# A change to a kernel

A Trainium2 kernel in raw Bass. Each change is traced through the code before it is run; then its result is given, and at the end why.

## The inputs

From the reference program:

~~~python
D_MODEL = 1024
BATCH = 1
SEQ = 128
DEPTH = 2
DEC_BATCH = 1
DEC_SEQ = 1024
PAST_LEN = 256
F32 = jnp.float32
GRID_W = 64
EPS = 1e-6
D_FF = 4 * D_MODEL
MIX_WIDTH = D_MODEL
N_EVEN = (DEPTH + 1) // 2
N_ODD = DEPTH // 2
N_DIR = 2
ATT_HEADS = 8
ATT_KV_HEADS = 2
HEAD_DIM = 64
ATT_WIDTH = ATT_HEADS * HEAD_DIM
ATT_KV_WIDTH = ATT_KV_HEADS * HEAD_DIM
ATT_GROUP = ATT_HEADS // ATT_KV_HEADS
ROPE_THETA = 10000.0
ROPE_PAIRS_PER_AXIS = HEAD_DIM // 4
Q_BLOCK = 128
MLSTM_HEADS = 4
MLSTM_HD = 128
MLSTM_WIDTH = MLSTM_HEADS * MLSTM_HD
MLSTM_CHUNK = 128
M_INIT = -1e30
LRU_WIDTH = 512
LRU_BLOCKS = 8
LRU_BD = LRU_WIDTH // LRU_BLOCKS
LRU_C = 8.0
CONV_W = 4
CONV_LEFT = 2
GLA_HEADS = 4
GLA_DK = 64
GLA_DV = 128
GLA_KW = GLA_HEADS * GLA_DK
GLA_WIDTH = GLA_HEADS * GLA_DV
GLA_RANK = 16
GLA_TAU = 16.0
GLA_CHUNK = 64
EVEN_SIZES = (ATT_WIDTH, ATT_KV_WIDTH, ATT_KV_WIDTH, MLSTM_WIDTH, MLSTM_WIDTH, MLSTM_WIDTH, MLSTM_WIDTH, N_DIR * MLSTM_HEADS, N_DIR * MLSTM_HEADS)
~~~

The reference program's inputs, by name, type and shape:

~~~text
x_prompt: float32 [1, 128, 1024]
x_sample: float32 [1, 1024, 1024]
cache_attn_k: float32 [1, 1, 2, 256, 64]
cache_attn_v: float32 [1, 1, 2, 256, 64]
state_mlstm_C: float32 [1, 1, 2, 4, 128, 128]
state_mlstm_n: float32 [1, 1, 2, 4, 128]
state_mlstm_m: float32 [1, 1, 2, 4]
state_lru_h: float32 [1, 1, 2, 512]
state_gla_S: float32 [1, 1, 2, 4, 64, 128]
c: float32 [1, 1024]
c_ctx: float32 [1024]
ada_w: float32 [2, 1024, 6144]
ada_b: float32 [2, 6144]
norm_mix_pre: float32 [2, 1024]
norm_mix_post: float32 [2, 1024]
norm_ffn_pre: float32 [2, 1024]
norm_ffn_post: float32 [2, 1024]
w_out: float32 [2, 1024, 1024]
ffn_w1: float32 [2, 1024, 4096]
ffn_w2: float32 [2, 4096, 1024]
w_in_even: float32 [1, 1024, 2832]
attn_q_norm: float32 [1, 64]
attn_k_norm: float32 [1, 64]
mlstm_i_bias: float32 [1, 2, 4]
mlstm_f_bias: float32 [1, 2, 4]
mlstm_norm: float32 [1, 512]
w_in_odd: float32 [1, 1024, 2592]
lru_conv_w: float32 [1, 4, 512]
lru_conv_b: float32 [1, 512]
lru_w_r: float32 [1, 2, 8, 64, 64]
lru_b_r: float32 [1, 2, 512]
lru_w_i: float32 [1, 2, 8, 64, 64]
lru_b_i: float32 [1, 2, 512]
lru_lambda: float32 [1, 2, 512]
gla_w_lr: float32 [1, 2, 16, 256]
gla_b_lr: float32 [1, 2, 256]
gla_norm: float32 [1, 512]
~~~

## The kernel

This version passes the check below. Parts that the changes do not touch are left out, as marked.

~~~python
from contextlib import ExitStack
import numpy as np
import concourse.bass as bass
from concourse import mybir
F32 = mybir.dt.float32
F32R = mybir.dt.float32r
ALU = mybir.AluOpType
ACT = mybir.ActivationFunctionType
AX = mybir.AxisListType
ds = bass.ds
P = 128
D = 1024
KD = D // P
SAMPLE_TILES, TILES = 8, 9
T = TILES * P
CTX = 8
# ... lines 17 to 22 left out
MH, MD = 4, 128
GH, GK, GV = 4, 64, 128
# ... lines 25 to 31 stand in the diff
NG = FF // FG
TB = 384
# ... lines 34 to 46 left out
    def link(self, ins):
        self.mark(ins)
        self.sync()
def trunk(nc, A):
    st = ExitStack()
    with st:
        slab = st.enter_context(nc.sbuf_tensor("slab", [P, 212800 // 4], F32))
        K = 1024
        SBUF0 = 16512
        CONST, AT0, WT0, RAW0, SCR0, END = 0, 14 * K, 86 * K, 154 * K, 170 * K, 170 * K + 38 * K - 230
        class Region:
            def __init__(self, start, end):
                self.at, self.end = start, end
            def __call__(self, name, shape, dt=F32):
                n = 4 * int(np.prod(shape[1:]))
                t = nc.alloc_sbuf_tensor_at(name, shape, dt, offset=SBUF0 + self.at)
                self.at += (n + 31) // 32 * 32
                assert self.at <= self.end, (name, self.at, self.end)
                return t
        sem = lambda name: st.enter_context(nc.semaphore(name))
        STAGE_SEMS = [36, 30, 15]
        stage_sets = [[sem(f"stage{b}_{n}") for n in range(STAGE_SEMS[b])] for b in range(3)]
        class Stage:
            def __init__(self, which, first=0):
                self.set = stage_sets[which][first:]
                self.names = {}
            def __call__(self, name):
                self.names[name] = self.set[len(self.names)]
                return self.names[name]
        psum = st.enter_context(nc.psum_tensor("psum", [P, 8, 512], F32))
# ... lines 77 to 88 left out
        gate_row_at = (const.at + 31) // 32 * 32
        gate_row = const("gate_row", [P, 2, D])
        relu_t = Region(gate_row_at, AT0)("relu_t", [P, 3, TB])
        AT = Region(AT0, WT0)("AT", [P, 2, KD, T], F32R)
# ... lines 93 to 98 left out
        ATf = AT[:].bitcast(F32)
# ... lines 100 to 102 left out
        sem_of = Stage(0)
# ... lines 104 to 119 left out
        def next_stage(eng, name, clear=()):
            barrier(eng, name)
            eng.drain()
            for which in clear:
                for s in stage_sets[which]:
                    nc.gpsimd.sem_clear(s)
# ... lines 126 to 145 left out
        COLUMNS = [(0, 512 * n) for n in range(4)] + [(1, 5120), (1, 5632)]
# ... lines 147 to 154 left out
        def col_load(sp, n):
            l, at = COLUMNS[n]
# ... lines 157 to 180 left out
        def col_keep(dve, n):
            l, at = COLUMNS[n]
# ... lines 183 to 190 left out
        def slot_source(q):
            l, at = (0, 2048 + 512 * q) if q < 8 else (1, 512 * (q - 8))
# ... lines 193 to 195 left out
        def ada_load(sp, q, h):
            l, at = slot_source(q)
# ... lines 198 to 214 left out
        def ada_products(pe, q):
# ... lines 216 to 218 left out
            for who in range(2):
                for m in range(4):
                    at = 256 + 2 * m + who
                    mm = nc.tensor.matmul(psum[:, 6 + s, at:at + 1], ada_acc[:, s, who, m * P:(m + 1) * P], ones[:, 0:1], start=True, stop=True)
            mm.then_inc(ada_sum[s], 1)
        def ada_keep(dve, q):
            l, at = slot_source(q)
# ... lines 226 to 254 left out
        def staged(eng, first, second, chain=None, per=0):
# ... lines 256 to 271 left out
        xs = [x_all, nc.dram_tensor("x_1", [TILES, P, D], F32, kind="Internal").ap(), nc.dram_tensor("x_2", [TILES, P, D], F32, kind="Internal").ap(),
              nc.dram_tensor("x_3", [TILES, P, D], F32, kind="Internal").ap(), A["y_all"]]
# ... lines 274 to 305 left out
        def norm_tensor(pe):
            B = norm_mix
# ... lines 308 to 338 left out
        def norm_scalar(act, chain):
            nc.scalar.preload_act_table_set("natural_log_exp_and_others")
            B = norm_mix
# ... lines 342 to 350 left out
            def keep(t):
                b, n = norm_unit(t)
                act.wait_ge(proj_sum[b], n + 1)
                if n:
                    act.wait_ge(proj_out[b], 16 * n)
                nc.scalar.activation(stage[b][:, :], psum[:, b, :], ACT.Copy).then_inc(proj_kept[b], 1)
# ... lines 357 to 371 left out
        def norm_vector(dve, chain):
            B = norm_mix
# ... lines 374 to 411 left out
        def gate_vector(dve, l, sub, diag=None, part=range(4)):
            diag = diag or (diag_mix, diag_ffn)[sub]
            for u in part:
                n = 4 * (2 * l + sub) + u
                if u >= 2:
                    dve.wait_ge(row_sum, n - 1)
                for k in range(4):
                    ins = nc.vector.tensor_scalar(diag[:, u % 2, k, :], ident[:, :], post_scale[:, l, sub, 4 * (u % 2) + k, u // 2:u // 2 + 1], None, ALU.mult)
                ins.then_inc(diag_ready, 1)
        def gate_tensor(pe, l, sub, diag=None, part=range(4), bank=6):
            diag = diag or (diag_mix, diag_ffn)[sub]
            for u in part:
                n = 4 * (2 * l + sub) + u
                pe.wait_ge(diag_ready, n + 1)
                if n >= 2:
                    pe.wait_ge(row_kept, n - 1)
                nc.tensor.matmul(psum[:, bank + u % 2, :], ones[:, :], diag[:, u % 2, :, :].rearrange("p k n -> p (k n)"), start=True, stop=True).then_inc(row_sum, 1)
        def gate_scalar(act, l, sub, part=range(4), bank=6):
            for u in part:
                n = 4 * (2 * l + sub) + u
                act.wait_ge(row_sum, n + 1)
                nc.scalar.activation(gate_row[:, u // 2, (u % 2) * 512:(u % 2 + 1) * 512], psum[:, bank + u % 2, :], ACT.Copy).then_inc(row_kept, 1)
        w_in = sem("w_in")
        w_high = sem("w_high")
        w_low = sem("w_low")
# ... lines 437 to 449 left out
        def load_group(sp, g):
            src, width = group_source(g)
            if g:
                sp.wait_ge(w_low, g)
            sp.dma_start(RAW[:, 0:KD * width].rearrange("p (k n) -> p k n", k=KD), src).then_inc(w_in, 16)
        def split_high(act, g, part=(0, 1)):
# ... lines 456 to 463 left out
        def split_low(pool, g, parts=1):
# ... lines 465 to 471 left out
            ins.then_inc(w_low, 1)
        proj_sum = [sem(f"proj_sum{s}") for s in range(3)]
        proj_kept = [sem(f"proj_kept{s}") for s in range(3)]
        proj_out = [sem(f"proj_out{s}") for s in range(3)]
        stage = [Region(at, end)(f"stage{n}", [P, 512]) for n, (at, end) in enumerate(
            ((WT0 + 64 * K, RAW0), (WT0 + 66 * K, RAW0), (gate_row_at + 8 * K, AT0)))]
        feat = [nc.dram_tensor("feat_even", [TILES, P, 2832], F32, kind="Internal").ap(),
# ... lines 479 to 485 stand in the diff
                return kind, 3, P
            return kind, max(1, width // P), min(P, width)
        def uses_before(l, c):
            return sum(group_shape(ll, cc)[1] for ll in range(LAYERS) for cc in range(N_GROUPS) if (ll, cc) < (l, c))
        def units(c, l=0):
            return 3 * group_shape(l, c)[1]
        def units_before(c):
            return sum(units(cc, 1) for cc in range(1, c))
# ... lines 494 to 510 left out
        def proj_unit(pe, l, c, i, s):
            kind, iters, feats = group_shape(l, c)
            g, width = 8 * l + c, GROUPS[l][c][1]
            for k in range(KD):
                for n, (a, b) in enumerate(PASSES):
                    first, last = k == 0 and n == 0, k == KD - 1 and n == 2
                    if kind == "T":
                        rows_ = slice(i * TB + s * P, i * TB + (s + 1) * P) if isinstance(i, int) else ds(i * TB + s * P, P)
                        mm = nc.tensor.matmul(psum[:, s, 0:width], AT[:, a, k, rows_], wt(g, b, width)[:, k, :], start=first, stop=last)
                    else:
                        cols_ = slice(i * P, i * P + feats) if isinstance(i, int) else ds(i * P, feats) if iters > 1 else slice(0, feats)
                        mm = nc.tensor.matmul(psum[0:feats, s, 0:TB], wt(g, a, width)[:, k, cols_], AT[:, b, k, s * TB:(s + 1) * TB], start=first, stop=last)
            mm.then_inc(proj_sum[s], 1)
        def proj_tensor(pe, l):
            for c in range(1, N_GROUPS):
                kind, iters, feats = group_shape(l, c)
                base = uses_before(l, c)
                pe.wait_ge(w_low, 8 * l + c + 1)
                for u in range(units(c, l)):
# ... lines 530 to 535 stand in the diff
                        continue
                    for q in products_at(c, u):
                        ada_products(pe, q)
# ... lines 539 to 544 stand in the diff
                if q:
                    ada_keep(dve, q - 1)
            ada_keep(dve, SLOTS - 1)
        def proj_scalar(act, chain, l):
            if l:
                lru_rate_scalar(act, chain)
            for c in range(1, N_GROUPS):
# ... lines 552 to 556 left out
                w = width if kind == "T" else TB
                def evacuate(i, s):
                    act.wait_ge(proj_sum[s], i + (base + 1))
                    act.wait_ge(proj_out[s], 16 * i + 16 * base)
                    nc.scalar.activation(stage[s][0:feats, 0:w], psum[0:feats, s, 0:w], ACT.Copy, scale=scale).then_inc(proj_kept[s], 1)
                for u in range(units(c, l)):
# ... lines 563 to 572 stand in the diff
                    sp.wait_ge(at_low[s], (5, 4)[s])
                for q, h in ((0, 0), (0, 1), (1, 0), (1, 1)):
                    ada_load(sp, q, h)
            for c in range(1, N_GROUPS):
                kind, iters, feats = group_shape(l, c)
                g, (c0, width, _), base = 8 * l + c, GROUPS[l][c], uses_before(l, c)
                if l == 0 and c + 2 < 6:
                    load_group(sp, g + 2)
                def out(i, s):
                    sp.wait_ge(proj_kept[s], i + (base + 1))
                    if kind == "T":
                        sp.dma_start(feat[l][ds(i * 3 + s, 1), :, c0:c0 + width].rearrange("a p n -> (a p) n"), stage[s][:, 0:width]).then_inc(proj_out[s], 16)
                    else:
                        sp.dma_start(featT[l][ds(i + FIRST_F[l][c], 1), 0:feats, s * TB:(s + 1) * TB].rearrange("a p n -> (a p) n"),
                                     stage[s][0:feats, 0:TB]).then_inc(proj_out[s], 16)
# ... lines 588 to 596 stand in the diff
                        for n in range(N_FIRST, N_FIRST + 2):
# ... lines 598 to 602 left out
            for s in range(3):
                sp.wait_ge(proj_out[s], 16 * uses_before(l, N_GROUPS))
# ... lines 605 to 712 left out
        def w_raw(g):
            at = 2048 * ((g + 1) % 2)
# ... lines 715 to 1111 left out
        def mlp_scalar(act, l):
            def keep(p, g, dst):
                act.wait_ge(f_done, step_nth(p, g))
                nc.scalar.activation(in_blocks(dst), both_banks(x_bank(g)), ACT.Copy).then_inc(x_kept, 1)
# ... lines 1116 to 1569 left out
        KEYS = PAST + SAMPLE_TILES * P
# ... lines 1571 to 1619 left out
        sem_of = Stage(1)
# ... lines 1621 to 1767 left out
        sem_of = Stage(0)
# ... lines 1769 to 1804 left out
        def mlqk_sync(sp):
            def chunk_load(v):
                s = v % 2
                for d in range(2):
                    tile = passing(v)[d]
                    if v >= 2:
                        sp.wait_ge(u_sum, nth(d, v - 2) + 1)
                    sp.dma_start(ml_k[s][d][:].rearrange("p h n -> p (h n)"), feat[0][tile, :, 1296:1808]).then_inc(ml_in[s][d], 16)
                    sp.dma_start(ml_q[s][d][:, :, :], featT[0][:, :, tile * P:(tile + 1) * P].rearrange("h p t -> p h t")).then_inc(ml_in[s][d], 16)
                    sp.dma_start(ml_wi[s][d][:].rearrange("p h n -> p (h n)"), wi_rows[d][tile:tile + 1, :].to_broadcast([P, 512])).then_inc(ml_in[s][d], 16)
                    sp.dma_start(ml_v[s][d][:, :, 0:MD], feat[0][tile, :, 1808:2320].rearrange("p (h n) -> p h n", h=4)).then_inc(ml_in[s][d], 16)
# ... lines 1816 to 2129 left out
        def att_tensor(pe):
# ... lines 2131 to 2155 left out
            def turned_scores(n, kt):
# ... lines 2157 to 2165 left out
                at = KEYS if t == CTX else kt * P
# ... lines 2167 to 2352 left out
        sem_of = Stage(1)
# ... lines 2354 to 2375 left out
        def out_sync(sp, l):
            B = norm_mix
# ... lines 2378 to 2403 left out
        def out_tensor(pe, l):
            B = norm_mix
# ... lines 2406 to 2464 left out
        def out_scalar(act, chain, l):
            B = norm_mix
# ... lines 2467 to 2563 left out
        def out_vector(dve, chain, l):
            B = norm_mix
# ... lines 2566 to 2640 left out
        LT = CX + P
# ... lines 2642 to 2648 stand in the diff
        l_g = l_xp[:, 2:LT + 2]
# ... lines 2650 to 2665 left out
        lru_out = nc.dram_tensor("lru_out", [4, P, T], F32, kind="Internal").ap()
        sem_of = Stage(0)
# ... lines 2668 to 2670 left out
        l_sum, l_gate, l_a_ready, l_sig, l_tanh, l_w_ready, l_sqrt = (sem_of(n) for n in ("l_sum", "l_gate", "l_a_ready", "l_sig", "l_tanh", "l_w_ready", "l_sqrt"))
        l_inner, l_gelu_tanh, l_gelu = (sem_of(n) for n in ("l_inner", "l_gelu_tanh", "l_gelu"))
# ... lines 2673 to 2680 stand in the diff
            sp.dma_start(l_conv[:, :, :], A["lru_conv"]).then_inc(l_const_in, 16)
            sp.dma_start(l_h0[:, :, :], A["lru_h0"]).then_inc(l_const_in, 16)
        def lru_x_load(sp, c):
# ... lines 2684 to 2687 left out
            if c >= 2:
                sp.wait_ge(l_gelu, c - 1)
            for u in (c, c + 4, c + 8):
                sp.wait_ge(proj_out[u % 3], 16 * (unit_nth(u) + 1))
            for part in range(2):
                tok_, pad = TOK[part], SPARE[part]
                sp.dma_start(l_xp[:, pad.start + 2:pad.stop + 2], featT[1][c][:, tok_]).then_inc(l_x_in, 16)
        def lru_mat_load(sp, c):
            if c:
                sp.wait_ge(l_sum, 4 * c)
            else:
                sp.wait_ge(l_clear, 1)
            sp.dma_start(l_mat[:, :, :], A["lru_mat"][c]).then_inc(l_mat_in, 16)
        def lru_gate_load(sp, c):
            sp.wait_ge(l_conv_ready, min(c + 2, 4))
            for s in range(3):
                sp.wait_ge(proj_out[s], 16 * (uses_before(1, 1) + c + 1))
            for part in range(2):
                tok_, pad = TOK[part], SPARE[part]
                sp.dma_start(l_g[:, pad], featT[1][c + 4][:, tok_]).then_inc(l_g_in, 16)
        def lru_store(sp, c):
            sp.wait_ge(l_out_ready, c + 1)
            for part in range(2):
# ... lines 2711 to 2726 stand in the diff
            sp.dma_start(A["new_h"], l_last[:, :, :]).then_inc(l_states_out, 16)
            sp.wait_ge(l_stored, 128)
            sp.wait_ge(l_states_out, 16)
        def lru_gate(pe, n, g):
            c, d = n // 2, n % 2
            pe.wait_ge(l_mat_in, 16 * (c + 1))
            pe.wait_ge(l_conv_ready, c + 1)
            if 2 * n + g:
                pe.wait_ge(l_gate, 2 * n + g)
            for b in range(3):
# ... lines 2737 to 2755 stand in the diff
                nc.scalar.activation(dst[:].rearrange("p (b n) -> p b n", b=3), psum[:, 3:6, 0:W3], ACT.Exp, scale=-1.0,
                                     bias=l_bias[:, c:c + 1, 2 * d + g]).then_inc(l_gate, 1)
                act.wait_ge(l_gate, 2 * n + g + 1)
            if k == 0:
                nc.scalar.preload_act_table_set("natural_log_exp_and_others")
# ... lines 2761 to 2771 left out
            elif k == 2:
                if n:
                    act.wait_ge(l_u, n)
# ... lines 2775 to 2789 left out
        def lru_vector(dve, chain):
# ... lines 2791 to 2814 left out
            def tile_out(c):
# ... lines 2816 to 2821 left out
                dve.wait_ge(l_gelu, c + 1)
# ... lines 2823 to 2836 left out
            for n in range(ROUNDS):
# ... lines 2838 to 2849 left out
                if d:
                    dve.wait_ge(l_gelu_tanh, c + 1)
                    nc.vector.scalar_tensor_tensor(l_t[:, :], l_t[:, :], 1.0, l_g, ALU.add, ALU.mult).then_inc(l_gelu, 1)
                dve.wait_ge(l_sqrt, n + 1)
                nc.vector.tensor_tensor(l_w[:, :], l_i[:, :], l_w[:, :], ALU.mult).then_inc(l_u, 1)
                dve.wait_ge(l_u, n + 1)
# ... lines 2856 to 2861 left out
        GT = P + 1
        glB = Region(SCR0, END)
# ... lines 2864 to 2981 stand in the diff
                nc.vector.tensor_scalar(mid[:, :, :], gate_sum[:, :, :, P // 2], sign / TAU, None, ALU.mult)
# ... lines 2983 to 2992 left out
        gl_S = glU("gl_S", [P, 4, 2 * P])
# ... lines 2994 to 2997 left out
        gt_decay = [both(f"gt_decay{s}", [P, 2], glU) for s in range(2)]
        gl_ring = [gl_E, both("gl_E_second", [P, 4, P], glU)]
        gt_W = [both("gt_W", [P, 4, P], glU), both("gt_W_odd", [P, 4, P], glW)]
        sem_of = Stage(0)
# ... lines 3002 to 3004 left out
            two(n) for n in ("wi_in", "wi_V", "wi_D", "wi_E", "wi_F", "wi_mm", "wi_put", "wi_o"))
# ... lines 3006 to 3012 stand in the diff
        T_BANK = 6
# ... lines 3014 to 3022 left out
        def chunk_load(sp, v):
            s = v % 2
            if v >= 2:
                sp.wait_ge(wi_o[s], v // 2)
            cols_ = slice(v * P, (v + 1) * P)
            for n, at in enumerate((10, 8, 10)):
                sp.dma_start(gl_kqk[s][:, 2 * n:2 * n + 2, :], featT[1][at:at + 2, :, cols_].rearrange("a p t -> p a t")).then_inc(wi_in[s], 16)
            sp.dma_start(gl_v[s][:, :], feat[1][v, :, 1536:2048]).then_inc(wi_in[s], 16)
        def backward_load(sp, v):
            tile = passing(v)[1]
            cols_ = slice(tile * P, (tile + 1) * P)
            if v:
                sp.wait_ge(gt_weighed[1], v)
            for n, at in enumerate((10, 8)):
                sp.dma_start(gt_kq[:, 2 * n:2 * n + 2, :], featT[1][at:at + 2, :, cols_].rearrange("a p t -> p a t")).then_inc(gt_in, 16)
            if v:
# ... lines 3039 to 3045 stand in the diff
                backward_load(sp, v)
                if v + 1 < TILES:
                    chunk_load(sp, v + 1)
            for d in range(2):
                sp.wait_ge(gt_S_new[d], TILES)
            for par in range(2):
                sp.dma_start(A["new_S"][par], gl_S[64 * par:64 * par + 64, :, par * P:(par + 1) * P]).then_inc(S_out, 16)
            sp.wait_ge(S_out, 32)
        def chunk_gpsimd(pool):
# ... lines 3055 to 3068 left out
            def copies(v):
                s = v % 2
                if v >= 2:
                    pool.wait_ge(wi_D[1], 3 * (v - 1))
# ... lines 3073 to 3078 stand in the diff
                pool.wait_ge(wi_V[s], j + 1)
                for step in range(2, NL + 1):
                    B, p = LEVELS[step - 1], step % 2
                    H = B // 2
                    E, V = halves(exponents(v, step)[:, :, :], B), halves(gl_V[s][:, :, :], B)
# ... lines 3084 to 3093 left out
        def chunk_scalar(act):
# ... lines 3095 to 3114 left out
            def keep_o(v):
                act.wait_ge(wi_o[v % 2], v // 2 + 1)
                nc.scalar.activation(h_sum[:, :, v * P:(v + 1) * P], psum[:, O_BANK, :].rearrange("p (h n) -> p h n", h=4), ACT.Copy, scale=GK ** -0.5).then_inc(o_kept, 1)
            def widest(v):
                exponents_free(act, v, 1)
                E = exponents(v, 1)
                for q in range(4):
                    V = gate_sum[:, q, v, 1 - q // 2:GT - q // 2]
# ... lines 3123 to 3128 stand in the diff
                    if step == 1:
                        widest(v)
                    else:
                        act.wait_ge(wi_D[p], per_level(v, step) + 1 if p == 0 else 3 * v + (step - 1) // 2)
                        E = exponents(v, step)[:, :, :]
# ... lines 3134 to 3136 left out
                        state_exp(v, 0, 1)
                    if step == 4:
# ... lines 3139 to 3144 stand in the diff
                    if step == 7:
                        keep_kT(v)
        def chunk_vector(dve):
            def factors(v, step):
                s, B, p = v % 2, LEVELS[step - 1], step % 2
                H = B // 2
                F, E, G = halves(gl_F[p][:, :, :], B), halves(exponents(v, step)[:, :, :], B), halves(gl_kqk[s][:, :, :], B)
# ... lines 3152 to 3154 left out
                nc.vector.tensor_tensor(F[:, :, :, H:B], E[:, :, :, H:B], G[:, 2:6, :, H:B], ALU.mult).then_inc(wi_F[p], 1)
# ... lines 3156 to 3179 left out
                else:
                    nc.vector.tensor_scalar(hs, part, GK ** -0.5, None, ALU.mult).then_inc(gt_b_kept, 1)
# ... lines 3182 to 3187 stand in the diff
                    dve.wait_ge(wi_o[v % 2], v // 2 + 1)
                for ct in range(2):
                    for par in range(2):
                        r, c = slice(64 * par, 64 * par + 64), slice(par * P, (par + 1) * P)
                        S = gl_S[r, 2 * d + ct, c]
                        ins = nc.vector.scalar_tensor_tensor(S, S, gt_decay[v % 2][d][r, ct:ct + 1], psum[r, U_BANK[d], (2 * ct + par) * P:(2 * ct + par + 1) * P], ALU.mult, ALU.add)
# ... lines 3194 to 3199 left out
            def behind(v, step):
# ... lines 3201 to 3203 left out
                elif step == 5:
                    new_state(v, 0)
                    if v == SAMPLE_TILES - 1:
                        for d in range(2):
                            dve.wait_ge(gt_S_new[d], SAMPLE_TILES)
                        nc.vector.memset(gl_S[:, :, :], 0.0).then_inc(S_reset, 1)
                        dve.wait_ge(S_reset, 1)
                elif step == 6:
                    if not o_is_first(v):
                        add_o(v)
# ... lines 3214 to 3222 stand in the diff
                        factors(v, step + 2)
                    if step == 0 and v:
# ... lines 3225 to 3232 left out
        def chunk_tensor(pe):
            def level(v, step):
# ... lines 3235 to 3238 left out
                for ct in range(2):
                    for d, first in ((0, True), (1, False)) if step else ((0, True),):
                        for par in range(2):
# ... lines 3242 to 3246 left out
                            B = LEVELS[step - 1]
# ... lines 3248 to 3250 left out
                            F = gl_F[p][r, 2 * d + ct, :]
                            mm = nc.tensor.matmul(blocks(out)[:, :, cols], F, blocks(F)[:, :, cols], start=True, stop=True)
                mm.then_inc(wi_mm[p], 1)
            def turn_keys(v):
# ... lines 3255 to 3258 left out
                    for ct in range(2):
                        mm = nc.tensor.transpose(psum[:, T_BANK, (2 * d + ct) * P:(2 * d + ct + 1) * P], gt_W[v % 2][d][:, ct, :], ident[:, :])
# ... lines 3261 to 3266 stand in the diff
                    mm = nc.tensor.matmul(psum[:, bank, 2 * ct * P:2 * (ct + 1) * P], gt_W[v % 2][d][:, 2 + ct, :], gl_S[:, 2 * d + ct, :], start=(stop or ct == 0), stop=stop)
                return mm
# ... lines 3269 to 3284 left out
                    mm = nc.tensor.matmul(psum[:, O_BANK, h * P:(h + 1) * P], wsum[s][:, 2 * (h % 2) + h // 2, :], gl_v[s][:, h * P:(h + 1) * P], start=False, stop=(h == 3))
                mm.then_inc(wi_o[s], 1)
# ... lines 3287 to 3293 stand in the diff
                for step in range(2, NL + 1):
# ... lines 3295 to 3305 left out
        def mixer_sync(sp, l):
            if l == 0:
                gates_sync(sp)
                next_stage(sp, "mLSTM gates")
                mlqk_sync(sp)
                next_stage(sp, "mLSTM chunks and norms")
# ... lines 3312 to 3319 stand in the diff
            if l == 0:
                gates_gpsimd(pool)
                next_stage(pool, "mLSTM gates", clear=(1, 2))
                mlqk_gpsimd(pool)
                next_stage(pool, "mLSTM chunks and norms", clear=(0,))
# ... lines 3325 to 3332 stand in the diff
            if l == 0:
                gates_scalar(act, chain)
                next_stage(act, "mLSTM gates")
                mlqk_scalar(act, chain)
                next_stage(act, "mLSTM chunks and norms")
# ... lines 3338 to 3345 stand in the diff
            if l == 0:
                gates_tensor(pe)
                next_stage(pe, "mLSTM gates")
                mlqk_tensor(pe)
                next_stage(pe, "mLSTM chunks and norms")
# ... lines 3351 to 3358 stand in the diff
            if l == 0:
                gates_vector(dve, chain)
                next_stage(dve, "mLSTM gates")
                mlqk_vector(dve, chain)
                next_stage(dve, "mLSTM chunks and norms")
# ... lines 3364 to 3371 stand in the diff
        @block.sync
# ... lines 3373 to 3386 left out
        def _(pool):
# ... lines 3388 to 3390 left out
            for l in range(LAYERS):
                proj_gpsimd(pool, l)
                next_stage(pool, f"in-projection {l}", clear=(0,))
                mixer_gpsimd(pool, l)
# ... lines 3395 to 3401 stand in the diff
        @block.scalar
# ... lines 3403 to 3453 left out
def mixer_arrays(i, cols):
# ... lines 3455 to 3481 left out
    a["gla_w"], a["gla_b"] = np.tile(w, (4, 1, 1)), cols(i["gla_b_lr"][0]).reshape(P, 4)
# ... lines 3483 to 3489 left out
def column_order():
    sizes = [HEADS * HD, KV * HD, KV * HD, 512, 512, 512, 512, 8, 8]
    at = np.cumsum([0] + sizes)
    q = np.concatenate([np.arange(h * HD, (h + 1) * HD) for j in range(4) for h in (j, j + 4)])
    part = [np.arange(at[i], at[i + 1]) for i in range(9)]
# ... lines 3495 to 3526 left out
~~~

## The check

Each version is built for the chip and then run in the instruction-level simulator with its race detector on. The run must end, and the outputs must be finite and agree with the reference within bounds. A version can fail by a data race, a semaphore race, a deadlock, NaN or inf, wrong values, a read of memory that it has not written, or a refusal by the build. The simulator fills memory that was never written with NaN and refuses most reads of bytes that still belong to an earlier tile.

## Change 1, to the kernel above

~~~diff
--- before.py
+++ after.py
@@ -25,7 +25,7 @@
 RANK = 16
 LW = 512
 EVEN_GROUPS = [(0, 512, "T"), (512, 272, "T"), (784, 512, "F"), (1296, 512, "T"), (1808, 512, "T"), (2320, 512, "T")]
-ODD_GROUPS = [(0, 512, "F"), (512, 512, "F"), (1024, 512, "F"), (1536, 512, "T"), (2048, 512, "T"), (2560, 32, "F")]
+ODD_GROUPS = [(0, 512, "F"), (512, 512, "F"), (2560, 32, "F"), (1024, 512, "F"), (1536, 512, "T"), (2048, 512, "T")]
 GROUPS = [EVEN_GROUPS, ODD_GROUPS]
 N_GROUPS = 6
 FG = 256
@@ -479,7 +479,7 @@
                 nc.dram_tensor("feat_odd", [TILES, P, 2592], F32, kind="Internal").ap()]
         featT = [nc.dram_tensor("featT_even", [4, P, T], F32, kind="Internal").ap(),
                  nc.dram_tensor("featT_odd", [13, P, T], F32, kind="Internal").ap()]
-        FIRST_F = [{2: 0}, {0: 0, 1: 4, 2: 8, 5: 12}]
+        FIRST_F = [{2: 0}, {0: 0, 1: 4, 2: 12, 3: 8}]
         def group_shape(l, c):
             _, width, kind = GROUPS[l][c]
             if kind == "T":
@@ -530,6 +530,7 @@
                     i, s = u // 3, u % 3
                     if l:
                         lru_tensor(pe, units_before(c) + u)
+                        decay_tensor(pe, units_before(c) + u)
                     pe.wait_ge(proj_kept[s], i + base)
                     proj_unit(pe, l, c, i, s)
                     if l:
@@ -539,6 +540,7 @@
         def proj_vector(dve, chain, l):
             if l:
                 lru_vector(dve, chain)
+                decay_vector(dve, chain)
                 return
             for q in range(SLOTS):
                 ada_latent(dve, q)
@@ -563,10 +565,13 @@
                     evacuate(u // 3, u % 3)
                     if l:
                         lru_scalar(act, chain, units_before(c) + u)
+                        decay_scalar(act, chain, units_before(c) + u)
         def proj_gpsimd(pool, l):
             for c in range(1, N_GROUPS):
                 if (l, c) != (0, 5):
                     split_low(pool, 8 * l + c + 1, 4 if l else 1)
+            if l:
+                decay_gpsimd(pool)
         def proj_sync(sp, l):
             if l == 0:
                 for s in range(2):
@@ -588,9 +593,10 @@
                 for u in range(units(c, l)):
                     out(u // 3, u % 3)
                     if l:
-                        if u == 3 and c + 2 < 7:
+                        if u == min(3, units(c, l) - 1) and c + 2 < 7:
                             load_group(sp, g + 2)
                         lru_sync(sp, units_before(c) + u)
+                        decay_sync(sp, units_before(c) + u)
                         continue
                     if (c, u) == (5, 1):
                         sp.wait_ge(*group_done(4))
@@ -2642,7 +2648,8 @@
         W3 = LT // 3
         SPARE = [slice(0, NS), slice(CX, LT)]
         TOK = [slice(0, NS), slice(NS, T)]
-        LRU_FROM, LRU_EVERY, ROUNDS = 1, 5, 8
+        LRU_AT = [1, 5, 10, 14, 19, 23, 27, 31, 35]
+        ROUNDS = 8
         lruB = Region(SCR0, END)
         lruA = Region(gate_row_at, gate_row_at + 8 * K)
         l_xp = lruB("l_xp", [P, LT + 3])
@@ -2673,8 +2680,7 @@
         l_u, l_scanned, l_out_ready, l_stored, l_states, l_states_out = (sem_of(n) for n in ("l_u", "l_scanned", "l_out_ready", "l_stored", "l_states", "l_states_out"))
         GELU_A, GELU_B = 0.044715, float(np.sqrt(2.0 / np.pi))
         def lru_at(v):
-            n, k = (v - LRU_FROM) // LRU_EVERY, (v - LRU_FROM) % LRU_EVERY
-            return (n, k) if 0 <= n < ROUNDS else (None, None)
+            return [(n, v - LRU_AT[n]) for n in range(ROUNDS) if 0 <= v - LRU_AT[n] <= 4]
         def lru_const_sync(sp):
             sp.dma_start(l_bias[:, :, :], A["lru_bias"]).then_inc(l_const_in, 16)
             sp.dma_start(l_lam[:, :, :], A["lru_lam"]).then_inc(l_const_in, 16)
@@ -2711,16 +2717,16 @@
                 sp.dma_start(lru_out[c][:, TOK[part]], l_h[:, SPARE[part]]).then_inc(l_stored, 16)
         def lru_sync(sp, v):
             for c in range(4):
-                at = LRU_FROM + 2 * LRU_EVERY * c
-                if c == 1 and v == LRU_FROM + 1:
+                at, next_at = LRU_AT[2 * c + 1], LRU_AT[2 * c + 2]
+                if c == 1 and v == LRU_AT[0] + 1:
                     lru_x_load(sp, 1)
-                if v == at + LRU_EVERY + 1:
+                if v == at + 1:
                     lru_gate_load(sp, c)
-                if v == at + LRU_EVERY + 2 and c + 1 < 4:
+                if v == at + 2 and c + 1 < 4:
                     lru_mat_load(sp, c + 1)
-                if v == at + 2 * LRU_EVERY and c + 2 < 4:
+                if v == next_at and c + 2 < 4:
                     lru_x_load(sp, c + 2)
-                if v == at + 2 * LRU_EVERY + 2:
+                if v == next_at + 2:
                     lru_store(sp, c)
         def lru_end_sync(sp):
             sp.wait_ge(l_states, 4)
@@ -2737,19 +2743,19 @@
                 mm = nc.tensor.matmul(psum[:, 3 + b, 0:W3], l_mat[:, 2 * d + g, :], l_xc[c % 2][:, b * W3:(b + 1) * W3], start=True, stop=True)
             mm.then_inc(l_sum, 1)
         def lru_tensor(pe, v):
-            n, k = lru_at(v)
-            if k == 0:
-                lru_gate(pe, n, 0)
-            if k == 2:
-                lru_gate(pe, n, 1)
+            for n, k in lru_at(v):
+                if k == 0:
+                    lru_gate(pe, n, 0)
+                if k == 2:
+                    lru_gate(pe, n, 1)
         def lru_rate_scalar(act, chain):
             act.wait_ge(l_abs, 1)
             chain.link(nc.scalar.activation(l_rate[:, :, :], l_rate[:, :, :], ACT.Exp))
             nc.scalar.activation(l_rate[:, :, :], l_rate[:, :, :], ACT.Ln, bias=ones[:, 0:1]).then_inc(l_soft, 1)
         def lru_scalar(act, chain, v):
-            n, k = lru_at(v)
-            if n is None:
-                return
+            for n, k in lru_at(v):
+                lru_step_scalar(act, chain, n, k)
+        def lru_step_scalar(act, chain, n, k):
             c, d = n // 2, n % 2
             def exp_gate(dst, g):
                 act.wait_ge(l_sum, 2 * n + g + 1)
@@ -2864,118 +2870,120 @@
         gate_sum = glB("gate_sum", [P, 4, TILES, GT])
         gl_shared = glB.at
         gl_log = glB("gl_log", [P, 4, TILES, GT])
+        xc_at, i_at = SCR0 + 4640, SCR0 + 3 * 4640
+        gl_x = Region(xc_at, xc_at + 4640)("gl_x", [P, T])
+        gl_w = Region(SCR0, SCR0 + 2 * K)("gl_w", [P, 4, P])
+        gl_xp = Region(i_at + 32, i_at + 4640)("gl_xp", [P, T], F32R)
+        mat_at = gate_row_at + 4640
+        gl_wp = Region(mat_at, mat_at + 2 * K)("gl_wp", [P, 4, P], F32R)
         glR = Region(RAW0, SCR0)
-        gl_x = glR("gl_x", [P, T])
-        gl_w = glR("gl_w", [P, 4, P])
-        gl_xp = glR("gl_xp", [P, T], F32R)
-        gl_wp = glR("gl_wp", [P, 4, P], F32R)
-        gl_b = glR("gl_b", [P, 4])
-        gl_keep = Region(WT0 + 56 * K, RAW0)("gl_keep", [P, TILES, GT])
+        gl_keep = glR("gl_keep", [P, TILES, GT])
+        gl_diag = glR("gl_diag", [P, 2, 4, P])
         glU = Region(WT0 + 32 * K, WT0 + 56 * K)
-        gate_end = glU("gate_end", [P, 4, TILES])
-        gate_mid = [glU(f"gate_mid{n}", [P, 4, TILES]) for n in range(2)]
-        sem_of = Stage(1)
-        gl_in = sem_of("gl_in")
-        gl_x_in = sem_of("gl_x_in")
+        bias_at = CONST + 2 * 512 + 768
+        glE = Region(bias_at, bias_at + 768)
+        gl_b = glE("gl_b", [P, 4])
+        gate_end = glE("gate_end", [P, 4, TILES])
+        gate_mid = [glE(f"gate_mid{n}", [P, 4, TILES]) for n in range(2)]
+        sem_of = Stage(2)
+        gl_in, gl_x_in = sem_of("gl_in"), sem_of("gl_x_in")
         gl_w_high, gl_w_low, gl_x_high, gl_x_low = (sem_of(n) for n in ("gl_w_high", "gl_w_low", "gl_x_high", "gl_x_low"))
-        gl_clear = sem_of("gl_clear")
-        gl_keep_ready = sem_of("gl_keep_ready")
-        gl_z = [sem_of(f"gl_z{n}") for n in range(2)]
-        gl_z_kept = [sem_of(f"gl_z_kept{n}") for n in range(2)]
-        gl_abs = sem_of("gl_abs")
-        gl_soft = sem_of("gl_soft")
-        gl_scanned = sem_of("gl_scanned")
+        gl_keep_ready, gl_z, gl_z_kept, gl_abs, gl_soft, gl_scanned = (
+            sem_of(n) for n in ("gl_keep_ready", "gl_z", "gl_z_kept", "gl_abs", "gl_soft", "gl_scanned"))
         lru_back = sem_of("lru_back")
+        gl_go = sem_of("gl_go")
+        X_AT, W_AT, PARTS_AT, Z_AT, ROWS_AT = 30, 35, 36, 38, 42
         QUADS = [slice(32 * n, 32 * n + 32) for n in range(4)]
-        def decay_sync(sp):
-            for rows_ in QUADS:
-                sp.dma_start(gl_x[rows_, :], featT[1][12, 0:32, :]).then_inc(gl_x_in, 16)
-            sp.dma_start(gl_w[:, :, :], A["gla_w"]).then_inc(gl_in, 16)
-            sp.dma_start(gl_b[:, :], A["gla_b"]).then_inc(gl_in, 16)
-            sp.wait_ge(gl_clear, 1)
-            chunk_load(sp, 0)
-            backward_load(sp, 0)
-            sp.wait_ge(S_clear, 1)
-            for par in range(2):
-                sp.dma_start(gl_S[64 * par:64 * par + 64, :, par * P:(par + 1) * P], A["gla_S"][par]).then_inc(S_in, 16)
-            for c in range(4):
-                sp.dma_start(ATf[:, 1, c, :], lru_out[c]).then_inc(lru_back, 16)
-            sp.wait_ge(lru_back, 64)
+        def decay_sync(sp, v):
+            if v == X_AT:
+                sp.dma_start(gl_b[:, :], A["gla_b"]).then_inc(gl_in, 16)
+                sp.wait_ge(l_u, 6)
+                for s in range(3):
+                    sp.wait_ge(proj_out[s], 16 * uses_before(1, 3))
+                for rows_ in QUADS:
+                    sp.dma_start(gl_x[rows_, :], featT[1][12, 0:32, :]).then_inc(gl_x_in, 16)
+            if v == W_AT:
+                sp.wait_ge(l_gelu, 4)
+                sp.dma_start(gl_w[:, :, :], A["gla_w"]).then_inc(gl_in, 16)
         def decay_gpsimd(pool):
-            nc.gpsimd.memset(gate_sum[:, :, :, 0:1], 0.0).then_inc(gl_clear, 1)
+            pool.wait_ge(w_low, 15)
             nc.gpsimd.memset(gl_keep[:, :, :], 1.0).then_inc(gl_keep_ready, 1)
-            nc.gpsimd.memset(gl_S[:, :, :], 0.0).then_inc(S_clear, 1)
             pool.wait_ge(gl_keep_ready, 1)
             nc.gpsimd.memset(gl_keep[:, :, 0:1], 0.0).then_inc(gl_keep_ready, 1)
-        def decay_tensor(pe):
-            gate_tensor(pe, 1, 0)
-            pe.wait_ge(gl_w_high, 1)
-            pe.wait_ge(gl_w_low, 2)
-            pe.wait_ge(gl_x_high, 1)
-            pe.wait_ge(gl_x_low, 1)
-            for n in range(4):
-                if n > 1:
-                    pe.wait_ge(gl_z_kept[n % 2], n // 2)
+        def decay_tensor(pe, v):
+            n = v - Z_AT
+            if n == 0:
+                pe.wait_ge(gl_w_high, 1)
+                pe.wait_ge(gl_w_low, 2)
+                pe.wait_ge(gl_x_high, 1)
+                pe.wait_ge(gl_x_low, 1)
+                pe.wait_ge(l_gate, 2 * ROUNDS)
+            if 0 <= n < 4:
+                pe.wait_ge(gl_z_kept, n)
                 for b in range(3):
-                    mm = nc.tensor.matmul(psum[:, 3 * (n % 2) + b, 0:TB], gl_wp[:, n, :], gl_xp[:, b * TB:(b + 1) * TB], start=True, stop=True)
-                mm.then_inc(gl_z[n % 2], 1)
+                    mm = nc.tensor.matmul(psum[:, 3 + b, 0:TB], gl_wp[:, n, :], gl_xp[:, b * TB:(b + 1) * TB], start=True, stop=True)
+                mm.then_inc(gl_z, 1)
+            if v in (ROWS_AT, ROWS_AT + 1):
+                part = v - ROWS_AT
+                gate_tensor(pe, 1, 0, gl_diag, part=range(2 * part, 2 * part + 2))
         flat_t = lambda a: a.rearrange("p t n -> p (t n)")
-        def decay_scalar(act, chain):
+        def decay_scalar(act, chain, v):
             def keep(n):
-                act.wait_ge(gl_z[n % 2], n // 2 + 1)
+                act.wait_ge(gl_z, n + 1)
                 nc.scalar.activation(gate_sum[:, n, :, :].rearrange("p (b t) n -> p b t n", b=3)[:, :, :, 1:GT],
-                                     psum[:, 3 * (n % 2):3 * (n % 2) + 3, 0:TB].rearrange("p b (t n) -> p b t n", t=3), ACT.Identity,
-                                     bias=gl_b[:, n:n + 1]).then_inc(gl_z_kept[n % 2], 1)
+                                     psum[:, 3:6, 0:TB].rearrange("p b (t n) -> p b t n", t=3), ACT.Identity,
+                                     bias=gl_b[:, n:n + 1]).then_inc(gl_z_kept, 1)
             def softplus(n):
                 act.wait_ge(gl_abs, n + 1)
-                log = flat_t(gl_log[:, n, :, :])
+                log = gl_log[:, n, :, 1:GT]
                 chain.link(nc.scalar.activation(log, log, ACT.Exp))
                 nc.scalar.activation(log, log, ACT.Ln, bias=ones[:, 0:1]).then_inc(gl_soft, 1)
-            nc.scalar.preload_act_table_set("natural_log_exp_and_others")
-            gate_scalar(act, 1, 0, [0])
-            act.wait_ge(gl_in, 32)
-            nc.scalar.activation(gl_wp[:, :, :], gl_w[:, :, :], ACT.Copy).then_inc(gl_w_high, 1)
-            gate_scalar(act, 1, 0, [1])
-            act.wait_ge(gl_x_in, 64)
-            nc.scalar.activation(gl_xp[:, :], gl_x[:, :], ACT.Copy).then_inc(gl_x_high, 1)
-            gate_scalar(act, 1, 0, [2, 3])
-            keep(0)
-            keep(1)
-            softplus(0)
-            keep(2)
-            softplus(1)
-            keep(3)
-            softplus(2)
-            softplus(3)
+            if v == PARTS_AT:
+                act.wait_ge(gl_x_in, 64)
+                act.wait_ge(l_u, ROUNDS)
+                nc.scalar.activation(gl_xp[:, :], gl_x[:, :], ACT.Copy).then_inc(gl_x_high, 1)
+                act.wait_ge(gl_in, 32)
+                act.wait_ge(l_sum, 2 * ROUNDS)
+                nc.scalar.activation(gl_wp[:, :, :], gl_w[:, :, :], ACT.Copy).then_inc(gl_w_high, 1)
+                nc.scalar.preload_act_table_set("natural_log_exp_and_others")
+            n = v - (Z_AT - 1)
+            if 0 <= n < 4:
+                keep(n)
+            if 0 <= n - 1 < 4:
+                softplus(n - 1)
+            if v in (ROWS_AT, ROWS_AT + 1):
+                part = v - ROWS_AT
+                gate_scalar(act, 1, 0, range(2 * part, 2 * part + 2))
         def decay_vector(dve, chain):
-            dve.wait_ge(gl_clear, 1)
             def magnitude(n):
-                dve.wait_ge(gl_z_kept[n % 2], n // 2 + 1)
-                z = flat_t(gate_sum[:, n, :, :])
-                nc.vector.scalar_tensor_tensor(flat_t(gl_log[:, n, :, :]), z, -1.0, z, ALU.mult, ALU.min).then_inc(gl_abs, 1)
+                dve.wait_ge(gl_z_kept, n + 1)
+                z = gate_sum[:, n, :, 1:GT]
+                nc.vector.scalar_tensor_tensor(gl_log[:, n, :, 1:GT], z, -1.0, z, ALU.mult, ALU.min).then_inc(gl_abs, 1)
             def sums(n):
-                log = flat_t(gl_log[:, n, :, :])
+                log = gl_log[:, n, :, 1:GT]
+                chain.link(nc.vector.memset(gl_log[:, n, :, 0:1], 0.0))
                 dve.wait_ge(gl_soft, n + 1)
-                chain.link(nc.vector.scalar_tensor_tensor(log, flat_t(gate_sum[:, n, :, :]), 0.0, log, ALU.min, ALU.subtract))
-                chain.link(nc.vector.memset(gl_log[:, n, :, 0:1], 0.0))
+                chain.link(nc.vector.scalar_tensor_tensor(log, gate_sum[:, n, :, 1:GT], 0.0, log, ALU.min, ALU.subtract))
                 dve.wait_ge(gl_keep_ready, 2)
-                nc.vector.tensor_tensor_scan(flat_t(gate_sum[:, n, :, :]), flat_t(gl_keep[:, :, :]), log, 0.0, ALU.mult, ALU.add).then_inc(gl_scanned, 1)
+                nc.vector.tensor_tensor_scan(flat_t(gate_sum[:, n, :, :]), flat_t(gl_keep[:, :, :]), flat_t(gl_log[:, n, :, :]), 0.0, ALU.mult, ALU.add).then_inc(gl_scanned, 1)
             gl_wpf, gl_xpf = gl_wp[:].bitcast(F32), gl_xp[:].bitcast(F32)
-            gate_vector(dve, 1, 0, part=[0, 1, 2])
+            dve.wait_ge(gl_x_high, 1)
+            nc.vector.tensor_tensor(gl_xp[64:128, :], gl_x[64:128, :], gl_xpf[64:128, :], ALU.subtract).then_inc(gl_x_low, 1)
             dve.wait_ge(gl_w_high, 1)
             for rows_ in (QUADS[1], QUADS[3]):
                 nc.vector.tensor_tensor(gl_wp[rows_, :, :], gl_w[rows_, :, :], gl_wpf[rows_, :, :], ALU.subtract).then_inc(gl_w_low, 1)
-            gate_vector(dve, 1, 0, part=[3])
-            dve.wait_ge(gl_x_high, 1)
-            nc.vector.tensor_tensor(gl_xp[64:128, :], gl_x[64:128, :], gl_xpf[64:128, :], ALU.subtract).then_inc(gl_x_low, 1)
             magnitude(0)
+            dve.wait_ge(w_low, 15)
+            gate_vector(dve, 1, 0, gl_diag, part=[0, 1])
             magnitude(1)
             sums(0)
+            dve.wait_ge(l_stored, 32 * 4)
             magnitude(2)
             sums(1)
             magnitude(3)
             sums(2)
             sums(3)
+            gate_vector(dve, 1, 0, gl_diag, part=[2, 3])
             dve.wait_ge(gl_scanned, 4)
             nc.vector.tensor_scalar(gate_end[:, :, :], gate_sum[:, :, :, P], 1.0 / TAU, None, ALU.mult)
             for mid, sign in zip(gate_mid, (1.0, -1.0)):
@@ -3006,7 +3014,7 @@
         o_kept = sem_of("o_kept")
         gt_exp, gt_weighed, gt_u, gt_S_new = (two(n) for n in ("gt_exp", "gt_weighed", "gt_u", "gt_S_new"))
         gt_in, gt_turned, gt_kT_kept, gt_b, gt_b_kept = (sem_of(n) for n in ("gt_in", "gt_turned", "gt_kT_kept", "gt_b", "gt_b_kept"))
-        S_clear, S_in, S_out, S_reset = (sem_of(n) for n in ("S_clear", "S_in", "S_out", "S_reset"))
+        S_in, S_out, S_reset = (sem_of(n) for n in ("S_in", "S_out", "S_reset"))
         lru_high = sem_of("lru_high")
         halves = lambda a, B: a.rearrange("p c (b n) -> p c b n", n=B)
         O_BANK, B_BANK, U_BANK = 4, 5, (7, 6)
@@ -3039,7 +3047,15 @@
                 sp.wait_ge(gt_u[1], v)
             sp.dma_start(gt_v[:, :], feat[1][tile, :, 1536:2048]).then_inc(gt_in, 16)
         def chunk_sync(sp):
+            sp.wait_ge(gl_go, 1)
+            sp.drain()
+            chunk_load(sp, 0)
             sp.dma_start(level_mask[:, :, :], A["level_mask"]).then_inc(wi_mask_in, 16)
+            for par in range(2):
+                sp.dma_start(gl_S[64 * par:64 * par + 64, :, par * P:(par + 1) * P], A["gla_S"][par]).then_inc(S_in, 16)
+            backward_load(sp, 0)
+            for c in range(4):
+                sp.dma_start(ATf[:, 1, c, :], lru_out[c]).then_inc(lru_back, 16)
             chunk_load(sp, 1)
             out_ahead(sp, 1)
             for v in range(1, TILES):
@@ -3073,6 +3089,7 @@
                 for d in range(2):
                     nc.gpsimd.tensor_copy(gl_V[s][:, 2 * d:2 * d + 2, :], gate_sum[:, 2 * d:2 * d + 2, v, 1 - d:GT - d])
                 nc.gpsimd.tensor_copy(gl_I[s][:, :, :], gate_sum[:, :, v, 1:GT]).then_inc(wi_V[s], 1)
+            nc.gpsimd.memset(gl_S[:, :, :], 0.0).then_inc(gl_go, 1)
             copies(0)
             for v in range(TILES):
                 s, j = v % 2, v // 2
@@ -3123,6 +3140,8 @@
                     nc.scalar.activation(E[:, q, 0:P // 2], V[:, 0:P // 2], ACT.Exp, scale=-1.0 / TAU, bias=gate_mid[0][:, q, v:v + 1])
                     ins = nc.scalar.activation(E[:, q, P // 2:P], V[:, P // 2:P], ACT.Exp, scale=1.0 / TAU, bias=gate_mid[1][:, q, v:v + 1])
                 ins.then_inc(wi_E[1], 1)
+            act.wait_ge(gl_go, 1)
+            act.drain()
             for v in range(TILES):
                 for step in range(1, NL + 1):
                     p = step % 2
@@ -3139,6 +3158,7 @@
                         state_exp(v, 1, 0)
                         state_exp(v, 1, 1)
                     if step == 5 and v < 4:
+                        act.wait_ge(lru_back, 64)
                         nc.scalar.activation(AT[:, 0, v, :], ATf[:, 1, v, :], ACT.Copy).then_inc(lru_high, 1)
                     if step == 6 and v and o_is_first(v - 1):
                         keep_o(v - 1)
@@ -3182,6 +3202,8 @@
             def new_state(v, d):
                 dve.wait_ge(gt_u[d], v + 1)
                 dve.wait_ge(gt_exp[d], v + 1)
+                if v == 0:
+                    dve.wait_ge(S_in, 32)
                 if d:
                     dve.wait_ge(gt_b, v + 1)
                 else:
@@ -3214,9 +3236,10 @@
                     if v < 4:
                         dve.wait_ge(lru_high, v + 1)
                         nc.vector.tensor_tensor(AT[:, 1, v, :], ATf[:, 1, v, :], ATf[:, 0, v, :], ALU.subtract)
+            dve.wait_ge(gl_go, 1)
+            dve.drain()
             first_factors(0)
             dve.wait_ge(wi_mask_in, 16)
-            dve.wait_ge(S_in, 32)
             for v in range(TILES):
                 for step in range(NL + 1):
                     if step + 2 <= NL:
@@ -3261,6 +3284,8 @@
                 mm.then_inc(gt_turned, 1)
             def from_state(v, d, bank, stop):
                 pe.wait_ge(gt_S_new[d], v)
+                if v == 0:
+                    pe.wait_ge(S_in, 32)
                 if v == CTX:
                     pe.wait_ge(S_reset, 1)
                 for ct in range(2):
@@ -3287,7 +3312,8 @@
             def begin(v):
                 pe.wait_ge(wi_in[v % 2], 64 * (v // 2) + 64)
                 level(v, 0)
-            pe.wait_ge(S_in, 32)
+            pe.wait_ge(gl_go, 1)
+            pe.drain()
             begin(0)
             level(0, 1)
             for v in range(TILES):
@@ -3312,8 +3338,6 @@
                 att_sync(sp)
                 next_stage(sp, "attention")
             else:
-                decay_sync(sp)
-                next_stage(sp, "GLA decays")
                 chunk_sync(sp)
                 next_stage(sp, "GLA chunks")
         def mixer_gpsimd(pool, l):
@@ -3325,8 +3349,6 @@
                 att_gpsimd(pool)
                 next_stage(pool, "attention")
             else:
-                decay_gpsimd(pool)
-                next_stage(pool, "GLA decays", clear=(1,))
                 chunk_gpsimd(pool)
                 next_stage(pool, "GLA chunks", clear=(0,))
         def mixer_scalar(act, chain, l):
@@ -3338,8 +3360,6 @@
                 att_scalar(act, chain)
                 next_stage(act, "attention")
             else:
-                decay_scalar(act, chain)
-                next_stage(act, "GLA decays")
                 chunk_scalar(act)
                 next_stage(act, "GLA chunks")
         def mixer_tensor(pe, l):
@@ -3351,8 +3371,6 @@
                 att_tensor(pe)
                 next_stage(pe, "attention")
             else:
-                decay_tensor(pe)
-                next_stage(pe, "GLA decays")
                 chunk_tensor(pe)
                 next_stage(pe, "GLA chunks")
         def mixer_vector(dve, chain, l):
@@ -3364,8 +3382,6 @@
                 att_vector(dve)
                 next_stage(dve, "attention")
             else:
-                decay_vector(dve, chain)
-                next_stage(dve, "GLA decays")
                 chunk_vector(dve)
                 next_stage(dve, "GLA chunks")
         block = st.enter_context(nc.Block())
@@ -3395,7 +3411,7 @@
                 out_gpsimd(pool, l)
                 mlp_gpsimd(pool, l)
                 if l + 1 < LAYERS:
-                    next_stage(pool, f"mlp {l}", clear=(1,))
+                    next_stage(pool, f"mlp {l}", clear=(1, 2))
                     end_gpsimd(pool)
                 else:
                     barrier(pool, "end")
~~~

### Trace

1. Hunks in order.
   - ODD_GROUPS: the 32-wide group moves to c=2. FIRST_F becomes {0:0, 1:4, 2:12, 3:8}.
   - proj_*: decay work is interleaved with units, and the load point becomes min(3, units-1).
   - LRU: LRU_AT replaces the fixed spacing, and lru_at returns a list.
   - Decay buffers move: gl_x, gl_w, gl_xp and gl_wp alias LRU buffers; gl_keep and gl_diag lie in RAW; gl_b, gate_end and gate_mid lie in constant space.
   - Semaphores move to Stage(2). PSUM banks are 3-5 for z and 6-7 for rows.
   - Chunk stage: gl_go starts it; gl_S, S_in and lru_back loads move there. The "GLA decays" barrier and clear=(1,) go; "mlp 0" clears (1, 2).

2. Group shapes. For l=1 the unit counts are c=1:12, c=2:3, c=3:12, c=4:9, c=5:9, giving starts 0, 12, 15, 27, 36 and a total of 45. featT rows 8-11 hold columns 1024-1535, which `(10, 8, 10)` reads, and row 12 holds the rank columns. The feat columns for "T" groups go by c0, so they do not move.

3. Can the short group starve the weight loads? At c=2, u=2 (v=14) sync calls load_group(12), which waits for w_low 12. That is split_low(11), the pool's c=2 item. Every group from c=1 to c=4 still issues one load (11, 12, 13, 14). The high-split lines are left out. The printed unit loop holds only evacuations, and sync's v=14 load follows out(14), whose evacuation needs nothing from group 12. No cycle appears in the printed lines.

4. LRU schedule. At v=5 the list is (0,4) then (1,0). PE gate n=1, g=0 waits l_gate 2, produced by ACT in round 0 at k≤4. The last round covers v=31..35. Sync offsets keep their distance from the odd round's start: gate loads at 6, 15, 24, 32 and matrix loads at 7, 16, 25. The x loads fall at 2, 10, 19. The only shortened gap before next_at, 23 to 27, belongs to c=2, where c+2<4 is false. Stores fall at 12, 21, 29, 37, all below 45. Each instruction stream keeps its round order.

5. Does interleaving deadlock? ACT at v=37 runs keep(0), waiting for gl_z 1 from PE's v=38 prefix. PE reaches it after unit 37, which needs only the evacuation of v=34. The same lead repeats: keep(3) at v=40 needs PE v=41, and unit 40 needs evacuation 37. PE at v=41 needs gl_z_kept 3, from ACT v=39. softplus(1) at v=39 needs magnitude(1), behind w_low 15; load 14 was issued at v=30. softplus(3) at v=41 needs l_stored 128, whose last store sync issues at v=37. The circle stays open everywhere.

6. Rows. u=0..3 give n=8..11. DVE makes diagonals 0,1 before magnitude(1). PE at v=42 waits diag_ready 9, 10. DVE parts 2,3 wait row_sum 9, 10, which PE v=42 supplies. PE v=43 waits row_kept 9, 10 from ACT v=42. These match.

7. Bytes relative to SCR0. gate_sum planes are 9·129·4 = 4644 B: 0-4644, 4644-9288, 9288-13932, 13932-18576. gl_w is 0-2048, gl_x 4640-9248, gl_xp 13952-18560. keep(0) covers gl_w and the first float of gl_x, yet gl_z 1 follows gl_w_low 2 and gl_x_low 1. keep(2) ends at 13932, below gl_xp. keep(3) waits for gl_z 4, after the last read of gl_xp.

8. Reuse of LRU bytes. gl_x waits `sp.wait_ge(l_u, 6)`; gl_w waits l_gelu 4, after the last read of l_g; gl_xp waits l_u 8, the product that reads l_i; gl_wp waits l_sum 16, the last matrix read. The addresses of l_xc, l_i and l_mat are left out, so the aliases themselves cannot be confirmed.

9. gl_log starts at 18592, planes ending 23236, 27880, 32524, 37168. With 4640-byte slots, plane 1 enters the slot at 27840 by 40 bytes, before the wait on l_stored. Is that slot l_h? Its line is left out. If l_h is the slot at 32480, magnitude(2) touches it first and `dve.wait_ge(l_stored, 32 * 4)` stands directly before. This stays an open risk, as does l_last, whose DMA is not covered by l_stored.

10. gate_row overlaps gl_wp (4640-6688). Row u=2 (4096-6144) is written at v=43 after row_sum, and PE matmuls complete in program order, so n=3 has read gl_wp. Rows 0,1 follow softplus(3), behind l_stored through gl_abs 4.

11. RAW. gl_keep takes 4672 B and gl_diag 4096 B, within 16 KiB. Pool and DVE both wait w_low 15, when group 14 is split and no load 15 is issued in this loop. The constant slot needs 32+160+320=512 of 768 B; its old owner is left out.

12. Uninitialised reads. gate_sum column 0 is no longer cleared, but magnitude and sums read 1:GT only. The scan reads gl_log column 0, memset to 0, and gl_keep column 0, zero, so it writes 0 there. It reads no old column 0.

13. PSUM. z in banks 3-5 waits l_gate 16, so every LRU read has ended. The next z waits gl_z_kept n. The projection keeps 0-2 and rows use 6-7.

14. Semaphores. Stage(2) names: 2+4+6+2 = 14 of 15. Set 0 is cleared by the pool after the in-projection barrier; gl_go is in set 2 and is raised by the pool's memset after the clears. SP, ACT, PE and DVE all wait for it before touching a set-0 semaphore. Set 2 is cleared at "mlp 0".

15. Removed waits. S_clear: the gl_S loads now follow gl_go, raised by the memset. S_in 32 is waited for at v=0 in new_state and from_state. lru_back 64 is waited for by ACT before the AT copies, and DVE follows lru_high. gl_clear guarded only the removed memset and the loads now behind gl_go.

16. Forecast: the riskiest access is gl_log over late LRU buffers, closed by the l_stored wait if l_h is the last slot; every printed chain closes. A data race through unseen addresses is the main alternative. A pass is expected.

Verdict before the run: it passes the check (chance of passing: 73 in 100).

### Result

The version passed the check. It also gave the right result on a Trainium2 chip.

## Why change 1 passed

A near version read memory that it had not written, or went out of bounds:

~~~text
RuntimeError: Attempt to read data for sbuf tensor gl_xp_233 (id: 191) accessed memory that's potentially conflicting with
  - gate_sum_229 (line 62, 
~~~

From that version to this one:

~~~diff
--- before.py
+++ after.py
@@ -2874,5 +2874,5 @@
         gl_x = Region(xc_at, xc_at + 4640)("gl_x", [P, T])
         gl_w = Region(SCR0, SCR0 + 2 * K)("gl_w", [P, 4, P])
-        gl_xp = Region(i_at, i_at + 4640)("gl_xp", [P, T], F32R)
+        gl_xp = Region(i_at + 32, i_at + 4640)("gl_xp", [P, T], F32R)
         mat_at = gate_row_at + 4640
         gl_wp = Region(mat_at, mat_at + 2 * K)("gl_wp", [P, 4, P], F32R)
@@ -3049,7 +3049,7 @@
         def chunk_sync(sp):
             sp.wait_ge(gl_go, 1)
+            sp.drain()
             chunk_load(sp, 0)
             sp.dma_start(level_mask[:, :, :], A["level_mask"]).then_inc(wi_mask_in, 16)
-            sp.wait_ge(gl_go, 2)
             for par in range(2):
                 sp.dma_start(gl_S[64 * par:64 * par + 64, :, par * P:(par + 1) * P], A["gla_S"][par]).then_inc(S_in, 16)
@@ -3090,7 +3090,6 @@
                     nc.gpsimd.tensor_copy(gl_V[s][:, 2 * d:2 * d + 2, :], gate_sum[:, 2 * d:2 * d + 2, v, 1 - d:GT - d])
                 nc.gpsimd.tensor_copy(gl_I[s][:, :, :], gate_sum[:, :, v, 1:GT]).then_inc(wi_V[s], 1)
-            pool.drain().then_inc(gl_go, 1)
+            nc.gpsimd.memset(gl_S[:, :, :], 0.0).then_inc(gl_go, 1)
             copies(0)
-            nc.gpsimd.memset(gl_S[:, :, :], 0.0).then_inc(gl_go, 1)
             for v in range(TILES):
                 s, j = v % 2, v // 2
@@ -3143,4 +3142,5 @@
                 ins.then_inc(wi_E[1], 1)
             act.wait_ge(gl_go, 1)
+            act.drain()
             for v in range(TILES):
                 for step in range(1, NL + 1):
@@ -3238,4 +3238,5 @@
                         nc.vector.tensor_tensor(AT[:, 1, v, :], ATf[:, 1, v, :], ATf[:, 0, v, :], ALU.subtract)
             dve.wait_ge(gl_go, 1)
+            dve.drain()
             first_factors(0)
             dve.wait_ge(wi_mask_in, 16)
@@ -3313,4 +3314,5 @@
                 level(v, 0)
             pe.wait_ge(gl_go, 1)
+            pe.drain()
             begin(0)
             level(0, 1)
~~~

The easiest place to break is `gl_xp`, which shares bytes with `gate_sum` while z is still being produced.

Each `gate_sum` plane is 9·129·4 = 4644 bytes. Relative to `SCR0`, plane 2 ends at 13932, and `i_at` is 3·4640 = 13920. In the near version `gl_xp` began at `i_at`, so `keep(2)` wrote its last 12 bytes over the first three floats of `gl_xp`. PE then waits `pe.wait_ge(gl_z_kept, n)` with n = 3, so the fourth product reads `gl_xp` after that write, on every schedule.

The message names a read of `gl_xp` conflicting with `gate_sum`. The reading instruction is not shown; the n = 3 matmul is the likely one.

`Region(i_at + 32, i_at + 4640)` moves the tile to 13952-18560, and 32 + 4608 = 4640 fits exactly. Plane 2 now stops 20 bytes below it. Plane 3 (13932-18576) still covers the tile, but `act.wait_ge(gl_z, n + 1)` in `keep(3)` holds that write until the last product has read it.

The deciding rule comes from the check and the message: the simulator refuses most reads of bytes since taken by another tensor, and this read of `gl_xp` was one. The overlap itself comes from the code.

The trace in hindsight. The forecast was right. Step 7 decided it: "keep(2) ends at 13932, below gl_xp", then `keep(3)` behind `gl_z` 4. Its plane bounds recount correctly.

Step 4 is false in "The only shortened gap before next_at, 23 to 27": `LRU_AT` also has 31 to 35, again 4 where 5 stood. For c = 3 that gap places only the last store, at v = 37, so nothing fails. Step 3 is false in "The printed unit loop holds only evacuations": for l = 1 the ACT loop also runs `lru_scalar` and `decay_scalar` after each evacuation. They follow `evacuate` in each iteration, and the pass shows that no cycle arises.

Steps 8, 9 and 11 rested on left-out lines: the addresses of `l_xc`, `l_i`, `l_mat`, `l_h` and `l_last`, and the old owner of the constant bytes. The pass shows no conflict there in the simulator, and the chip run gave the right result; neither shows those addresses. Step 16 ranked `gl_log` above `gl_xp`, where the near version failed.

To carry over. When padded planes (here 129 columns) overlay tiles laid out at another pitch, compute each plane's end in bytes and check which planes are written before the overlaid tile's last read.
